# A change to a kernel

A Trainium2 kernel in Tile. Each change is traced through the code before it is run; then its result is given, and at the end why.

## The inputs

From the reference program:

~~~python
D_MODEL = 1024
BATCH = 1
SEQ = 256
DEPTH = 2
GRID_W = 64
CTX_LEN = 256
HEAD_DIM = 64
ROPE_BASE = 10000.0
Q_BLOCK = 128
NORM_EPS = 1e-6
LN_EPS = 1e-5
CONV_CH = D_MODEL // 2
CONV_WIDTH = 31
GQA_HEADS = (D_MODEL // 2) // HEAD_DIM
GQA_KV_HEADS = GQA_HEADS // 4
GQA_GROUP = GQA_HEADS // GQA_KV_HEADS
GQA_Q_W = GQA_HEADS * HEAD_DIM
GQA_KV_W = GQA_KV_HEADS * HEAD_DIM
EVEN_IN = 2 * CONV_CH + GQA_Q_W + 2 * GQA_KV_W
EVEN_MIX = CONV_CH + GQA_Q_W
DIFF_HEADS = D_MODEL // (2 * HEAD_DIM)
DIFF_V_DIM = 2 * HEAD_DIM
DIFF_QK_W = DIFF_HEADS * 2 * HEAD_DIM
ODD_IN = 3 * DIFF_QK_W
FFN_DIM = (7 * D_MODEL) // 2
N_EXPERTS = 8
TOP_K = 2
N_EVEN = (DEPTH + 1) // 2
N_ODD = DEPTH // 2
kernel_name = 'hybrid_conv_gqa_diffattn_moe_dit'
_drawn_inputs = setup_inputs
def setup_inputs(seed: int = 0) -> dict:
    key = jax.random.key(seed)
    ks = iter(jax.random.split(key, 32))
    f32 = jnp.float32
    D, F = D_MODEL, FFN_DIM
    def nrm(shape, scale):
        return jax.random.normal(next(ks), shape, f32) * scale
    def gain(shape):
        return 1.0 + nrm(shape, 0.02)
    return {
        'x': nrm((BATCH, SEQ, D), 1.0),
        'c': nrm((BATCH, D), 1.0),
        'ctx': nrm((BATCH, CTX_LEN, D), 1.0),
        'c_ctx': nrm((D,), 1.0),
        'ada_w': nrm((DEPTH, D, 6 * D), 0.5 * D ** -0.5),
        'ada_b': nrm((DEPTH, 6 * D), 0.02),
        'norm1_g': gain((DEPTH, D)),
        'norm2_g': gain((DEPTH, D)),
        'ev_w_in': nrm((N_EVEN, D, EVEN_IN), D ** -0.5),
        'ev_conv_w': nrm((N_EVEN, CONV_WIDTH, CONV_CH), CONV_WIDTH ** -0.5),
        'ev_ln_g': gain((N_EVEN, CONV_CH)),
        'ev_ln_b': nrm((N_EVEN, CONV_CH), 0.02),
        'ev_q_norm_g': gain((N_EVEN, HEAD_DIM)),
        'ev_k_norm_g': gain((N_EVEN, HEAD_DIM)),
        'ev_w_out': nrm((N_EVEN, EVEN_MIX, D), EVEN_MIX ** -0.5),
        'ev_ffn_wg': nrm((N_EVEN, D, F), D ** -0.5),
        'ev_ffn_wu': nrm((N_EVEN, D, F), D ** -0.5),
        'ev_ffn_wd': nrm((N_EVEN, F, D), F ** -0.5),
        'od_w_in': nrm((N_ODD, D, ODD_IN), D ** -0.5),
        'od_lam': nrm((N_ODD, 4, HEAD_DIM), 0.1),
        'od_subln_g': gain((N_ODD, DIFF_V_DIM)),
        'od_w_out': nrm((N_ODD, DIFF_HEADS * DIFF_V_DIM, D), (DIFF_HEADS * DIFF_V_DIM) ** -0.5),
        'od_router_w': nrm((N_ODD, D, N_EXPERTS), D ** -0.5),
        'od_moe_wg': nrm((N_ODD, N_EXPERTS, D, F), D ** -0.5),
        'od_moe_wu': nrm((N_ODD, N_EXPERTS, D, F), D ** -0.5),
        'od_moe_wd': nrm((N_ODD, N_EXPERTS, F, D), F ** -0.5),
        'final_norm_g': gain((D,)),
    }
def setup_inputs(seed=0):
    import zlib
    import numpy as np
    out = dict(_drawn_inputs(seed))
    spreads = {}
    factors = {'norm1_g': 5.401,
     'norm2_g': 3.923,
     'ev_ln_g': 8.0,
     'ev_ln_b': 8.0,
     'ev_q_norm_g': 8.0,
     'ev_k_norm_g': 8.0,
     'od_lam': 3.533,
     'od_subln_g': 8.0,
     'final_norm_g': 2.783}
    for name, (base, spread) in spreads.items():
        noise = np.random.default_rng([zlib.crc32(name.encode()), seed]).standard_normal(out[name].shape)
        drawn = base * np.exp(spread * noise) if base else spread * noise
        out[name] = __import__('jax').numpy.asarray(drawn.astype(out[name].dtype))
    for name, factor in factors.items():
        out[name] = (out[name] * factor).astype(out[name].dtype)
    return out
~~~

## The kernel

This version passes the check below. Parts that the changes do not touch are left out, as marked.

~~~python
import math
from contextlib import ExitStack
import numpy as np
import concourse.bass as bass
import concourse.tile as tile
from concourse import mybir
from concourse.masks import make_identity
F32 = mybir.dt.float32
F32R = mybir.dt.float32r
I32 = mybir.dt.int32
AF = mybir.ActivationFunctionType
OP = mybir.AluOpType
# ... lines 13 to 17 left out
class Stream:
    def __init__(self, nc, pool, source, order, raw):
# ... lines 20 to 23 left out
        self.tiles, self.left, self.parts = {}, {}, {}
        self.free = [(f"whi{i}", f"wlo{i}") for i in range(4)]
        self.home = set(self.free)
        self.slot = {}
        self.pending = []
        if order is not None:
# ... lines 30 to 32 left out
    def start(self):
        if self.order is not None:
# ... lines 35 to 41 left out
    def more_raw(self, slots):
        self.rawfree += slots
        self.start()
    def load(self, key):
        t = self.rawfree.pop(0)
        src = self.source(key)
        self.nc.sync.dma_start(t.rearrange("p (a b) -> p a b", a=src.shape[1]), src)
        self.tiles[key] = t
        self.left[key] = 2
    def pump(self):
        while self.next_dma < len(self.dmas):
# ... lines 53 to 56 left out
    def used(self, key, n=1):
        self.left[key] -= n
        if self.left[key] == 0:
            self.rawfree.append(self.tiles[key])
        if self.order is not None:
            self.pump()
    def raw(self, key):
        self.log.append(("n", key))
        if self.order is None and key not in self.tiles:
# ... lines 66 to 68 left out
    def split(self, key, half):
# ... lines 70 to 72 left out
        tags = self.free.pop(0)
        hi = self.pool.tile([128, 1024], F32R, name="whi", tag=tags[0], bufs=1)
        lo = self.pool.tile([128, 1024], F32R, name="wlo", tag=tags[1], bufs=1)
        self.nc.scalar.copy(hi, src)
        self.parts[key, half] = (hi, lo)
        self.slot[key, half] = tags
        self.pending.append((key, src, hi, lo))
    def low(self):
        while self.pending:
            key, src, hi, lo = self.pending.pop(0)
            self.nc.vector.tensor_tensor(lo, src, hi.bitcast(F32), op=OP.subtract)
            self.used(key)
    def step(self, n=1):
        if self.order is None:
            return
        self.low()
        while n > 0 and self.free and self.next_split < len(self.splits):
            key, half = self.splits[self.next_split]
            if key not in self.tiles:
                return
            self.split(key, half)
            self.next_split += 1
            n -= 1
    def get(self, key, half):
        self.log.append(("s", key, half))
        if self.order is None:
# ... lines 99 to 102 left out
        else:
            while (key, half) not in self.parts:
# ... lines 105 to 109 left out
        if any(r[2] is self.parts[key, half][0] for r in self.pending):
            self.low()
        return self.parts[key, half]
    def done(self, key, *halves):
        for h in halves:
            self.parts.pop((key, h))
            tags = self.slot.pop((key, h))
            if tags in self.home:
                self.free.append(tags)
def build(nc, tc, a, out, order, dbg=None, stop=None):
    ctx = ExitStack()
    pool = ctx.enter_context(tc.tile_pool(name="sb", bufs=1))
    psum = ctx.enter_context(tc.tile_pool(name="ps", bufs=1, space=bass.MemoryType.PSUM))
    ctx.enter_context(tc.manual_schedule())
    def T(shape, name, dt=F32, tag=None, bufs=1):
        return pool.tile(shape, dt, name=name, tag=tag or name, bufs=bufs)
    PB = {"mm": 4, "tr": 2, "av": 1, "ad": 1}
    def PS(tag, shape=None):
        t = psum.tile([128, 512], F32, name=tag, tag=tag, bufs=PB[tag])
        return t
    def W(name="w", n=512):
        t = pool.tile([128, 640], F32, name=name, tag="w", bufs=3)
        return t[:, :n]
# ... lines 133 to 140 left out
    def parts(hi, lo, src):
        nc.scalar.copy(hi, src)
        nc.vector.tensor_tensor(lo, src, hi.bitcast(F32), op=OP.subtract)
    kview = lambda ap, n: ap.rearrange("(k p) n -> p k n", p=128)
    def source(key):
        kind = key[0]
        if kind == "ada":
# ... lines 148 to 164 left out
        if kind == "odin":
            c0 = key[1] * 1024 + key[2] * 256
            return a["od_w_in"][0][:, c0:c0 + 256].rearrange("(k p) n -> p k n", p=128)
# ... lines 168 to 174 left out
    ws = Stream(nc, pool, source, order, raws)
    cst = T([128, 272], "cst")
    rows = W("rows", 128)[0:24]
    prm = W("prm", 128)
# ... lines 179 to 197 left out
    cwn = T([31, 512], "cwn", tag="cA", )
# ... lines 199 to 224 left out
    zero = W("zero")
# ... lines 226 to 239 left out
    def ada(l, m, native):
        t = T([128, 8, 2], f"mod{l}{m}")
        for cb in range(4):
            key = ("ada", l, m * 4 + cb)
            if cb % 2 == 0:
                ps = PS("ad")
            o = ps[:, (cb % 2) * 256:(cb % 2) * 256 + 256]
            if native:
                r = ws.raw(key).rearrange("p (k n) -> p k n", k=8)
                for k in range(8):
                    mm(o[0:2], s32[:, k, :], r[:, k, :], start=k == 0, stop=k == 7)
                    if k == 3:
                        yield
                ws.used(key, 2)
            else:
                for h in range(2):
                    un = [x.rearrange("p (k n) -> p k n", k=4) for x in ws.get(key, h)]
                    for k in range(4):
                        for q in range(2):
                            mm(o, s4[:, h * 4 + k, :], un[q][:, k, :], start=h == 0 and k == 0 and q == 0,
                               stop=h == 1 and k == 3 and q == 1)
                    ws.done(key, h)
                    ws.step()
                    if h == 0:
                        yield
            if cb % 2 == 0:
                yield
                continue
            nr = 2 if native else 4
            row = W("row")
            nc.scalar.copy(row[0:nr], ps[0:nr])
            yield
            ps = PS("ad")
            for j in range(4):
                tr(ps[:, j * nr:(j + 1) * nr], row[0:nr, j * 128:(j + 1) * 128])
            j0 = (cb // 2) * 4
            b0 = l * 48 + m * 8 + j0
            bias = prmT[:, b0:b0 + 4].unsqueeze(2).to_broadcast([128, 4, 2])
            if native:
                nc.vector.tensor_tensor(t[:, j0:j0 + 4], ps[:, 0:8].rearrange("p (j s) -> p j s", j=4), bias, op=OP.add)
            else:
                nc.vector.tensor_reduce(t[:, j0:j0 + 4], ps[:, 0:16].rearrange("p (j h s) -> p j s h", j=4, h=2),
                                        op=OP.add, axis=AX.X)
                nc.vector.tensor_tensor(t[:, j0:j0 + 4], t[:, j0:j0 + 4], bias, op=OP.add)
            yield
        mod[l, m] = t
    def run(g, n=10 ** 9):
        for _ in range(n):
            try:
                next(g)
            except StopIteration:
                return False
        return True
    def norm_cols(l, which):
        g = prmT[:, 96 + 16 * which + 8 * l:96 + 16 * which + 8 * l + 8].unsqueeze(2).to_broadcast([128, 8, 2])
        A = T([128, 8, 2], f"nA{l}{which}")
        nc.vector.scalar_tensor_tensor(A, mod[l, 1 + 3 * which], 1.0, g, op0=OP.add, op1=OP.mult)
        return A, mod[l, 3 * which]
    def gates(l, m, ns, g):
        for s in range(ns):
            for h in range(2):
                p = PS("tr")
# ... lines 302 to 308 stand in the diff
        nc.vector.tensor_scalar(v, src, scale, eps, op0=OP.mult, op1=OP.add)
        r = SM(n, "r")
        nc.gpsimd.tensor_tensor(r, v, mhalf[:, :n], op=OP.pow)
        return r
    def rms_rows(ts, xn):
        for i, t in enumerate(ts):
            ss = SM(1, "ss")
            nc.scalar.activation(xn[i], X[t], AF.Square, accum_out=ss)
            r = powm(ss, 1, 1.0 / D, 1e-6)
            nc.vector.tensor_scalar(xn[i], X[t], r, None, op0=OP.mult)
            yield
# ... lines 320 to 326 stand in the diff
        for k in range(8):
# ... lines 328 to 334 stand in the diff
                                        op1=OP.add)
            yield k, h
            if hi is not None:
                if prev is not None:
                    parts(hi[:, k - 1, :], lo[:, k - 1, :], prev)
                prev = h
        if hi is not None:
            parts(hi[:, 7, :], lo[:, 7, :], prev)
    def new_h(name):
        return (T([128, 8, 512], name + "hi", F32R, tag="hThi"), T([128, 8, 512], name + "lo", F32R, tag="hTlo"))
    xn = xn_tiles(4)
    run(ada(0, 1, False))
    a00, rr = ada(0, 0, False), rms_rows(range(4), xn)
    for i in range(100):
        more = run(a00, 2)
        if i >= 1:
            run(rr, 1)
        if not more:
            break
    run(rr)
    hT = new_h("hT")
    for _ in norm_T(xn, norm_cols(0, 0), *hT):
        ws.step()
    dump("hT0", hT[0].bitcast(F32))
    if stop == "norm1":
        ctx.close()
        return ws
    ypad = T([128, 4, 2, 286], "ypad", tag="cA")
    for j in range(4):
        nc.gpsimd.memset(ypad[:, j, :, 0:15], 0.0)
        nc.gpsimd.memset(ypad[:, j, :, 271:286], 0.0)
    def ag(col, banks):
        for i in range(4):
# ... lines 368 to 374 left out
            ws.step()
    ba = [PS("mm") for _ in range(4)]
    ag(0, ba)
    for j in range(4):
        nc.scalar.copy(ypad[:, j, :, 15:271], ba[j].rearrange("p (s n) -> p s n", s=2))
    bg = [PS("tr"), PS("tr"), PS("av"), PS("ad")]
    ag(1, bg)
    for j in range(4):
        sg = W("sg")
        nc.scalar.activation(sg, bg[j], AF.Sigmoid)
        y = ypad[:, j, :, 15:271]
        nc.vector.tensor_tensor(y, y, sg.rearrange("p (s n) -> p s n", s=2), op=OP.mult)
    dump("ypad", ypad)
    cacc = T([128, 4, 2, 256], "cacc", tag="cB")
    NP = 20
    cpool = {}
    def conv_v():
        for j in range(4):
            nc.vector.tensor_scalar(cacc[:, j], ypad[:, j, :, 0:256], cw[:, j, 0:1], None, op0=OP.mult)
            yield
            for w in range(1, 31 - NP):
                nc.vector.scalar_tensor_tensor(cacc[:, j], ypad[:, j, :, w:w + 256], cw[:, j, w:w + 1], cacc[:, j],
                                               op0=OP.mult, op1=OP.add)
                yield
            while (j, "done") not in cpool:
                run(convp, 1)
            nc.vector.tensor_tensor(cacc[:, j], cacc[:, j], cpool[j].rearrange("p (s n) -> p s n", s=2), op=OP.add)
            yield
    def conv_p():
# ... lines 404 to 415 left out
        for i, (j, w) in enumerate(todo):
            if i + 1 < len(todo):
                product(i + 1)
            if w > 31 - NP:
                nc.gpsimd.tensor_tensor(cpool[j], cpool[j], prod.pop(i), op=OP.add)
# ... lines 421 to 427 left out
    for i, g in enumerate((gq, gk)):
        for t in range(2):
            nc.gpsimd.tensor_tensor(CG[:, i, t], ropc[:, 0, t], g, op=OP.mult)
# ... lines 431 to 433 left out
            for h in range(2):
                nc.gpsimd.tensor_tensor(ov[:, :, h, :], sv[:, :, h, :], gv[:, :, 1 - h, :], op=OP.mult)
    def rope(o, x, cos, sin, nh, tmp):
        x3 = x.rearrange("p (h d) -> p h d", d=64)
        o3 = o.rearrange("p (h d) -> p h d", d=64)
        t5 = tmp.rearrange("p (h x f i) -> p h x f i", h=nh, x=2, f=2)
        x5 = x.rearrange("p (h x f i) -> p h x f i", h=nh, x=2, f=2)
        s4_ = sin.rearrange("p (x f i) -> p x f i", x=2, f=2)
        for f in range(2):
            sb = s4_[:, :, f, :].unsqueeze(1).to_broadcast([128, nh, 2, 16])
            nc.vector.tensor_tensor(t5[:, :, :, f, :], x5[:, :, :, 1 - f, :], sb, op=OP.mult)
        nc.vector.tensor_tensor(o3, x3, cos.unsqueeze(1).to_broadcast([128, nh, 64]), op=OP.mult)
        nc.vector.tensor_tensor(o, o, tmp, op=OP.add)
# ... lines 447 to 457 left out
    def rope_or_gain(t, i, nh, src, r, dst, tmp):
        n = nh * 64
        xq = W("qn", n)
        nc.vector.tensor_tensor(heads(xq), heads(src), r.unsqueeze(2).to_broadcast([128, nh, 64]), op=OP.mult)
        if t < 2:
            rope(dst, xq, CG[:, i, t], SG[:, i, t], nh, tmp)
        else:
            nc.vector.tensor_tensor(heads(dst), heads(xq), (gq, gk)[i].unsqueeze(1).to_broadcast([128, nh, 64]),
                                    op=OP.mult)
# ... lines 467 to 486 left out
    def q_evac(t):
        sq = W("sq")
# ... lines 489 to 503 left out
    ws.step()
    kv_proj(1)
    krs[0] = kv_evac(0)
    kv_proj(2)
    ws.step()
    krs[1] = kv_evac(1)
    kv_proj(3)
    ws.done(("win", 3, 0), 0, 1)
    bq = [PS("mm") for _ in range(4)]
    un = [[t.rearrange("p (k n) -> p k n", k=2) for t in ws.get(("win", 2, i // 2), i % 2)] for i in range(4)]
    krs[2] = kv_evac(2)
    krs[3] = kv_evac(3)
    for t in range(4):
        for k in range(8):
            mm3(bq[t], [x[:, k, t * 128:(t + 1) * 128] for x in hT], [x[:, k % 2, :] for x in un[k // 2]],
                k == 0, k == 7)
        qrs[t] = q_evac(t) if t < 3 else None
        if t < 2:
            for i in (2 * t, 2 * t + 1):
                kv_T(i, krs.pop(i), PS("av"))
        else:
            q_T(t - 2, qrs.pop(t - 2), PS("tr"))
        run(convp, 3)
    for i in range(4):
        ws.done(("win", 2, i // 2), i % 2)
    def q_last():
        qrs[3] = q_evac(3)
        yield
        q_T(2, qrs.pop(2), PS("tr"))
        yield
        yield
        yield
        q_T(3, qrs.pop(3), PS("tr"))
        yield
# ... lines 538 to 544 stand in the diff
                n -= 1
            else:
                fillers.pop(0)
    def row_max(sc):
        mx = SM(1, "mx")
        nc.vector.tensor_reduce(mx, sc, op=OP.max, axis=AX.X)
        nm = SM(1, "nm")
        nc.vector.tensor_scalar(nm, mx, -0.125, None, op0=OP.mult)
        return nm
    def row_exp(sc, nm):
        pt = pool.tile([128, 512], F32, name="p", tag="p", bufs=4)[:, :sc.shape[1]]
        sm = SM(1, "sum")
        nc.scalar.activation(pt, sc, AF.Exp, bias=nm, scale=0.125, accum_out=sm)
        return pt, sm
    units = [(t, h) for t in range(4) for h in range(8)]
    def ev_A(i):
        t, h = units[i]
        g, rs = h // 4, slice((h % 2) * 64, (h % 2) * 64 + 64)
        nk = 512 if t < 2 else 256
        sc = PS("mm")[:, :nk]
        q = [qT[q][g][rs, (h // 2) % 2, t * 128:(t + 1) * 128] for q in range(2)]
        k = [kT[q][rs, g, 512 - nk:512] for q in range(2)]
        mm3(sc, q, k, True, True)
        st[i] = (sc, row_max(sc))
    def ev_exp(i):
        st[i] = row_exp(*st[i])
    def ev_B(i):
        pt, sm = st[i]
        r = SM(1, "rc")
        nc.vector.reciprocal(r, sm)
        nc.vector.tensor_scalar(pt, pt, r, None, op0=OP.mult)
    def ev_C(i):
        pt, _ = st.pop(i)
# ... lines 578 to 584 left out
        hi, lo = [x[:, 0:nk // 128, s * 128:(s + 1) * 128] for x in st["t", u]]
        src = p[:, :nk].rearrange("p (b n) -> p b n", n=128)
        nc.scalar.copy(hi, src)
        return lambda: nc.vector.tensor_tensor(lo, src, hi.bitcast(F32), op=OP.subtract)
    av = {}
    def ev_D(u):
        t, h = units[2 * u]
        j = h // 2
        hl = st.pop(("t", u))
        nb = 4 if t < 2 else 2
        if j % 2 == 0:
            av[0] = PS("av")
        o = av[0][:, (j % 2) * 256:(j % 2) * 256 + 256]
# ... lines 598 to 601 left out
        if j % 2 == 1:
            for s in range(2):
                rs = slice(s * 64, s * 64 + 64)
                src = av[0].rearrange("p (j s n) -> p s j n", j=2, s=2)[rs, s]
# ... lines 606 to 608 left out
    def conv_ln():
        yn[0] = T([128, 4, 512], "yn", tag="cA")
        for t in range(4):
# ... lines 612 to 619 left out
            nc.vector.tensor_scalar(yn[0][:, t], p, mv[:, 0:1], r, op0=OP.subtract, op1=OP.mult)
            yield
    def conv_silu():
        for j in range(4):
# ... lines 624 to 626 left out
            cs = W("cs")
# ... lines 628 to 631 left out
    n = len(units)
    for i in range(3):
        ev_A(i)
        ev_exp(i)
        run(qlast, 1)
        fill(1)
    ev_B(0)
    ev_B(1)
    for i in range(n + 2):
        if i + 3 < n:
            ev_A(i + 3)
        run(qlast, 1)
        low = ev_C(i) if i < n else None
        if i + 3 < n:
            ev_exp(i + 3)
        if i + 2 < n:
            ev_B(i + 2)
        ws.low()
        run(convg, 2)
        if low:
            low()
        run(convp, 3)
        if i >= 3 and i % 2 == 1:
            ev_D((i - 3) // 2)
        fill(1)
        if i >= 20:
            run(convg)
            run(lng, 1)
        ws.step()
    dump("qT", qT[0][0].bitcast(F32))
    dump("kT", kT[0].bitcast(F32))
# ... lines 663 to 677 stand in the diff
            un = [t.rearrange("p (k n) -> p k n", k=2) for t in ws.get(("wout", 0, half_, kk // 2), kk % 2)]
            for t in range(4):
                for kt in range(2):
                    k = kk * 2 + kt
                    mm3(bo[t], [x[:, k, t * 128:(t + 1) * 128] for x in cat], [x[:, kt, :] for x in un],
                        i == 0 and kt == 0, i == 3 and kt == 1)
            ws.done(("wout", 0, half_, kk // 2), kk % 2)
            ws.step()
# ... lines 686 to 710 stand in the diff
        b = {}
        hi = lo = None
        if c < 14:
            hi = pool.tile([128, 2, 512], F32R, name="hidhi", tag=f"b{c % 2}", bufs=1)
            lo = pool.tile([128, 2, 512], F32R, name="hidlo", tag=f"b{2 + c % 2}", bufs=1)
            hid[c] = (hi, lo)
            sg = {}
            for kind in ("fg", "fu"):
                un = [[t.rearrange("p (k n) -> p k n", k=4) for t in ws.get((kind, c), h)] for h in range(2)]
                for j in range(2):
                    p = PS("mm")
                    for k in range(8):
                        mm3(p, [t[:, k % 4, j * 128:(j + 1) * 128] for t in un[k // 4]],
                            [t[:, k, :] for t in h2], k == 0, k == 7)
                    if j == 1:
                        ws.done((kind, c), 0, 1)
                    if kind == "fg":
                        sg[j] = pool.tile([128, 512], F32, name="silu", tag=("pthi", "ptlo")[j], bufs=2)
                        nc.scalar.activation(sg[j], p, AF.Silu)
                    else:
                        nc.vector.tensor_tensor(sg[j], p, sg[j], op=OP.mult)
# ... lines 732 to 738 stand in the diff
            hl = hid.pop(c - 1)
            un = [ws.get(("fd", c - 1), h) for h in range(2)]
            i = 0
            for t in range(4):
                for o in range(2):
                    p = PS(("tr", "tr", "av")[i % 3])
                    for f in range(2):
                        mm3(p, [x[:, f, t * 128:(t + 1) * 128] for x in hl],
                            [x[:, o * 512:(o + 1) * 512] for x in un[f]], f == 0, f == 1)
                    residual(t, o * 512, o * 512 + 512, p, g, nc.vector if c == 14 else None)
# ... lines 749 to 761 stand in the diff
        dump(f"x2_{t}", X[t])
# ... lines 763 to 770 stand in the diff
    lamb = W("lamb", 256)
    dq(lamb, bass.AP(tensor=a["od_lam"].tensor, offset=a["od_lam"].offset, ap=[[0, 128], [1, 256]]))
    lt = W("lt", 128)
    lr = SM(2, "lr")
    for i in range(2):
        nc.vector.tensor_tensor(lt[:, 64 * i:64 * i + 64], lamb[:, 128 * i:128 * i + 64],
                                lamb[:, 128 * i + 64:128 * i + 128], op=OP.mult)
    nc.vector.tensor_reduce(lr, lt.rearrange("p (i n) -> p i n", i=2), op=OP.add, axis=AX.X)
    le = SM(2, "le")
    nc.scalar.activation(le, lr, AF.Exp)
    nlam = T([128, 1], "nlam")
    nc.vector.tensor_tensor(nlam, le[:, 1:2], le[:, 0:1], op=OP.subtract)
    nc.vector.tensor_scalar(nlam, nlam, -LAM_INIT, None, op0=OP.add)
    gl = bc(a["od_subln_g"], 128, "gl")
    nc.vector.tensor_scalar(gl, gl, 1.0 - LAM_INIT, None, op0=OP.mult)
    qall = T([128, 2, 2, 512], "qall", F32R, tag="cA")
    ocl = T([128, 8, 256], "ocl", F32R, tag="cB")
    och = [T([128, 4, 256], f"och{i}", F32R, tag=f"x{2 + i}") for i in range(2)]
    kv1 = {}
    pend = []
    def late(age):
        while pend and pend[0][0] <= age:
            pend.pop(0)[1]()
    tick = [0]
    def proj1(g):
        q = [qall[:, g % 2, i] for i in range(2)]
        k = [T([128, 2, 512], f"k1{i}", F32R, tag=f"b{(g % 2) * 2 + i}") for i in range(2)]
        v = [T([128, 4, 256], f"v1{i}", F32R, tag=f"b{4 + (g % 2) * 2 + i}") for i in range(2)]
        kv1[g] = (q, k, v)
        def turn(w, r, t0):
            p = PS("tr")
# ... lines 802 to 809 left out
        for w, nt in ((0, 2), (1, 4), (2, 4)):
            un = [[t.rearrange("p (k n) -> p k n", k=4) for t in ws.get(("odin", w, g), h)] for h in range(2)]
            for t in range(nt):
# ... lines 813 to 820 left out
                ws.step()
                tick[0] += 1
                if t % 2 == 1:
# ... lines 824 to 826 left out
                    else:
                        r = W("r")
                        if t0 == 0:
                            tmp = W("rt")
                            for i in range(2):
                                sl = slice(i * 256, i * 256 + 256)
                                rope(r[:, sl], b[:, sl], ropc[:, 0, i], ropc[:, 1, i], 4, tmp[:, sl])
                        else:
                            nc.scalar.copy(r, b)
                        pend.append((tick[0] + (2 if t0 == 0 else 1), lambda w=w, r=r, t0=t0: turn(w, r, t0)))
                yield
                late(tick[0])
    def att1(g):
        q, k, v = kv1.pop(g)
# ... lines 841 to 850 left out
        def B(i):
            p0, m0 = s1.pop(i)
            p1, m1 = s1.pop(i + 1)
# ... lines 854 to 856 left out
            nc.vector.tensor_tensor(r[:, 1:2], r[:, 1:2], nlam, op=OP.mult)
            nc.gpsimd.tensor_scalar(p0, p0, r[:, 0:1], 0.0, op0=OP.mult, op1=OP.add)
            nc.vector.scalar_tensor_tensor(p0, p1, r[:, 1:2], p0, op0=OP.mult, op1=OP.add)
            s1["a", i // 2] = p0
        def C(j):
            at = s1.pop(("a", j))
# ... lines 863 to 865 left out
            hi = pool.tile([128, 512], F32R, name="pthi", tag="pthi", bufs=2)
            lo = pool.tile([128, 512], F32R, name="ptlo", tag="ptlo", bufs=2)
            parts(hi, lo, p)
            s1["t", j] = (hi, lo)
        ob = {}
        def Dd(j):
            h, t, _ = un[2 * j]
            hl = s1.pop(("t", j))
            if j == 0:
                ob[0] = PS("av")
# ... lines 876 to 884 left out
        A(3)
        yield
        for j in range(4):
            C(j)
            if j + 1 < 4:
                B(2 * j + 2)
            if 2 * j + 4 < 8:
                A(2 * j + 4)
                A(2 * j + 5)
            yield
            Dd(j)
            yield
        o4 = ob[0].rearrange("p (j n) -> p j n", j=4)
        sq = W("osq")
        nc.scalar.activation(sq, ob[0], AF.Square)
        ss = SM(4, "oss")
        nc.vector.tensor_reduce(ss, sq.rearrange("p (j n) -> p j n", j=4), op=OP.add, axis=AX.X)
        r = powm(ss, 4, 1.0 / 128, 1e-6)
        on = W("on")
        for j in range(4):
            nc.vector.scalar_tensor_tensor(on[:, j * 128:(j + 1) * 128], ob[0][:, j * 128:(j + 1) * 128], r[:, j:j + 1],
                                           gl, op0=OP.mult, op1=OP.mult)
        yield
        yield
        p = PS("tr")
        for j in range(4):
            h, t, _ = un[2 * j]
            tr(p[:, h * 256 + t * 128:h * 256 + t * 128 + 128], on[:, j * 128:(j + 1) * 128])
        pv = p.rearrange("p (h n) -> p h n", h=2)
        h0 = g * 2
# ... lines 915 to 937 stand in the diff
        for i in range(4):
            un = [t.rearrange("p (k n) -> p k n", k=2) for t in ws.get(("wout", 1, half_, i // 2), i % 2)]
            for t in range(2):
                for kt in range(2):
                    k = i * 2 + kt
                    mm3(bo[t], [och[k // 4][:, k % 4, t * 128:(t + 1) * 128], ocl[:, k, t * 128:(t + 1) * 128]],
# ... lines 944 to 970 stand in the diff
    def best(src, n):
        v = T([128, 2], f"v{n}")
        nc.vector.tensor_reduce(v, src, op=OP.max, axis=AX.X)
        e = T([128, 2, 8], f"eq{n}")
        nc.vector.tensor_tensor(e, src, v.unsqueeze(2).to_broadcast([128, 2, 8]), op=OP.is_equal)
        nc.vector.tensor_tensor(e, e, revb, op=OP.mult)
        m = T([128, 2], f"mr{n}")
        nc.vector.tensor_reduce(m, e, op=OP.max, axis=AX.X)
        nc.vector.tensor_tensor(e, revb, m.unsqueeze(2).to_broadcast([128, 2, 8]), op=OP.is_equal)
        return v, e
    v1, o1 = best(L, 1)
    L2 = T([128, 2, 8], "L2")
    nc.vector.scalar_tensor_tensor(L2, o1, -3.0e38, L, op0=OP.mult, op1=OP.add)
    v2, o2 = best(L2, 2)
    e2 = T([128, 2], "e2")
    nc.vector.tensor_tensor(e2, v2, v1, op=OP.subtract)
    nc.scalar.activation(e2, e2, AF.Exp)
    w1 = T([128, 2], "w1")
    nc.vector.tensor_scalar(w1, e2, 1.0, None, op0=OP.add)
    nc.vector.reciprocal(w1, w1)
    nc.vector.tensor_tensor(e2, e2, w1, op=OP.mult)
    comb = T([128, 2, 8], "comb")
    ctmp = T([128, 2, 8], "ctmp")
    nc.vector.tensor_tensor(comb, o1, w1.unsqueeze(2).to_broadcast([128, 2, 8]), op=OP.mult)
    nc.vector.tensor_tensor(ctmp, o2, e2.unsqueeze(2).to_broadcast([128, 2, 8]), op=OP.mult)
    nc.vector.tensor_tensor(comb, comb, ctmp, op=OP.add)
    mask = T([128, 2, 8], "mask")
    ones = pool.tile([128, 512], F32, name="ones", tag="p", bufs=4)[:, 0:128]
    nc.vector.memset(ones, 1.0)
    nc.vector.tensor_tensor(mask, o1, o2, op=OP.add)
    pp = PS("av")
# ... lines 1002 to 1014 left out
    ya = [T([128, 1024], f"ya{t}", tag=f"x{2 + t}") for t in range(2)]
    hFp = T([128, 2, 2, 512], "hF", F32R, tag="cB")
    def one_hot(poscol, maskcol, tag):
        S = T([128, 2, 128], "S", F32R, tag=tag)
        for t in range(2):
            nc.vector.tensor_scalar(S[:, t], iota, poscol(t), maskcol(t), op0=OP.is_equal, op1=OP.mult)
# ... lines 1021 to 1026 left out
    def rows_of(S, q, hh):
# ... lines 1028 to 1034 left out
        for k in range(4):
            kk = q * 4 + k
            nc.scalar.activation(hh[:, k], p[:, k * 128:(k + 1) * 128], AF.Identity, scale=AB[0][:, kk, 0:1],
                                 bias=AB[1][:, kk, 0:1])
    xg, PTs = {}, {}
    PTb = T([128, 2, 256], "PTb", F32R, tag="b7")
    def gather(e):
# ... lines 1042 to 1045 left out
        hi = T([128, 8, 128], "xghi", F32R, tag=f"b{e % 2}")
        lo = T([128, 8, 128], "xglo", F32R, tag=f"b{2 + e % 2}")
        yield
        for q in range(2):
            hh = W("hg").rearrange("p (k n) -> p k n", k=4)
            rows_of(S, q, hh)
            yield
            parts(hi[:, q * 4:q * 4 + 4], lo[:, q * 4:q * 4 + 4], hh)
        xg[e] = (hi, lo)
# ... lines 1055 to 1057 left out
    def moe_up(i):
        e, c = steps[i]
        b = []
        for kind in ("g", "u"):
            p = PS("mm")
            b.append(p)
            for q in range(4):
# ... lines 1065 to 1069 left out
                ws.step()
            if kind == "g":
                side()
        sg = W("sg2")
        nc.scalar.activation(sg, b[0], AF.Silu)
        nc.vector.tensor_tensor(sg, b[1], sg, op=OP.mult)
# ... lines 1076 to 1082 left out
        parts(hl[0], hl[1], p)
        hF[i] = hl
    def moe_down(i):
        e, c = steps[i]
        if c == 0:
            acc[e] = (PS("av"), PS("ad"))
        hl = hF.pop(i)
        for f in range(4):
            un = ws.get(("d", e, c, f // 2), f % 2)
            for o in range(2):
                mm3(acc[e][o], [x[:, f * 128:(f + 1) * 128] for x in hl], [x[:, o * 512:(o + 1) * 512] for x in un],
                    c == 0 and f == 0, c == 6 and f == 3)
            ws.done(("d", e, c, f // 2), f % 2)
            ws.step()
            if f == 1:
                side()
        if c == 6:
            hi = T([128, 1024], "ohi", F32R, tag="b4")
            lo = T([128, 1024], "olo", F32R, tag="b5")
            for o in range(2):
                parts(hi[:, o * 512:(o + 1) * 512], lo[:, o * 512:(o + 1) * 512], acc[e][o])
            outp[e] = (hi, lo)
    def combine(hl, PT, col, first):
        for t in range(2):
            for o in range(2):
                p = PS("tr")
                for q in range(2):
                    mm(p, PT[:, t * 128:(t + 1) * 128], hl[q][:, o * 512:(o + 1) * 512], start=q == 0, stop=q == 1)
                y = ya[t][:, o * 512:(o + 1) * 512]
                if first:
                    nc.vector.tensor_scalar(y, p, col(t), None, op0=OP.mult)
# ... lines 1114 to 1120 stand in the diff
    def side():
        while jobs and not run(jobs[0], 1):
            jobs.pop(0)
    n = len(steps)
    for i in range(n + 1):
        if i < n:
            e, c = steps[i]
            if c == 1 and e > 0:
                jobs.append(combine(outp.pop(e - 1), PTs.pop(e - 1), lambda t, e=e: comb[:, t, e - 1:e], e == 1))
            if c == 3 and e + 1 < NE:
                jobs.append(gather(e + 1))
            sg = moe_up(i)
        if i >= 1:
            moe_down(i - 1)
        if i < n:
            moe_t(i, sg)
    e = NE - 1
    run(combine(outp.pop(e), PTs.pop(e), lambda t: comb[:, t, e:e + 1], False))
    cnt = nc.values_load(cint[0:1, 0:1], min_val=0, max_val=256)
    ecol = T([128, 1], "ecol")
    nc.vector.memset(ecol, 0.0)
    with tc.If(cnt > 128):
        with tc.For_i(0, NE, 1) as ei:
            oh = T([128, 8], "oh")
            nc.vector.tensor_scalar(oh, iota8, ecol, None, op0=OP.is_equal)
            cols = {}
            for nm, src in (("pos", pos), ("mask", mask), ("comb", comb)):
                x = T([128, 2, 8], "x_" + nm, tag="L2")
                nc.vector.tensor_tensor(x, src, oh.unsqueeze(1).to_broadcast([128, 2, 8]), op=OP.mult)
                y = T([128, 2], "y_" + nm)
                nc.vector.tensor_reduce(y, x, op=OP.add, axis=AX.X)
# ... lines 1152 to 1156 left out
            hh = T([128, 8, 128], "hg2", tag="b6")
            for q in range(2):
                rows_of(S, q, hh[:, q * 4:q * 4 + 4])
            ac = (PS("av"), PS("ad"))
            def wsrc(name, r0, r1, c0, c1):
                w = a[name][0]
                return w[bass.ds(ei, 1), r0:r1, c0:c1].rearrange("o (k p) n -> p (o k) n", p=128)
            rot = [0]
            def rawt(name, r0, r1, c0, c1):
                s = wsrc(name, r0, r1, c0, c1)
# ... lines 1167 to 1171 left out
            for c in range(7):
                b = []
                for nm in ("od_moe_wg", "od_moe_wu"):
                    p = PS("mm")
                    b.append(p)
                    for q in range(2):
                        w = rawt(nm, q * 512, q * 512 + 512, c * 512, c * 512 + 512)
                        for k in range(4):
                            mm(p, hh[:, q * 4 + k], w[:, k, :], start=q == 0 and k == 0, stop=q == 1 and k == 3)
                sg = W("sg3")
                nc.scalar.activation(sg, b[0], AF.Silu)
                nc.vector.tensor_tensor(sg, b[1], sg, op=OP.mult)
                p = PS("tr")
                for f in range(4):
                    tr(p[:, f * 128:(f + 1) * 128], sg[:, f * 128:(f + 1) * 128])
                hf = W("hf3")
                nc.vector.tensor_copy(hf, p)
                for q in range(2):
                    w = rawt("od_moe_wd", c * 512 + q * 256, c * 512 + q * 256 + 256, 0, 1024)
                    for f in range(2):
                        ff = q * 2 + f
                        for o in range(2):
                            mm(ac[o], hf[:, ff * 128:(ff + 1) * 128], w[:, f, o * 512:(o + 1) * 512],
                               start=c == 0 and ff == 0, stop=c == 6 and ff == 3)
            hi = T([128, 1024], "ohi", F32R, tag="b4")
            lo = T([128, 1024], "olo", F32R, tag="b5")
            for o in range(2):
                parts(hi[:, o * 512:(o + 1) * 512], lo[:, o * 512:(o + 1) * 512], ac[o])
            run(combine((hi, lo), PT, lambda t: cols["comb"][:, t:t + 1], False))
            nc.vector.tensor_scalar(ecol, ecol, 1.0, None, op0=OP.add)
    for t in range(2):
# ... lines 1203 to 1212 stand in the diff
        r = powm(ss, 1, 1.0 / D, 1e-6)
        nc.vector.scalar_tensor_tensor(ya[t], X[t], r, fg, op0=OP.mult, op1=OP.mult)
        nc.sync.dma_start(out[0, t * 128:(t + 1) * 128], ya[t])
    ctx.close()
    return ws
_INS = ['x', 'c', 'ctx', 'c_ctx', 'ada_w', 'ada_b', 'norm1_g', 'norm2_g', 'ev_w_in', 'ev_conv_w', 'ev_ln_g',
        'ev_ln_b', 'ev_q_norm_g', 'ev_k_norm_g', 'ev_w_out', 'ev_ffn_wg', 'ev_ffn_wu', 'ev_ffn_wd', 'od_w_in',
        'od_lam', 'od_subln_g', 'od_w_out', 'od_router_w', 'od_moe_wg', 'od_moe_wu', 'od_moe_wd', 'final_norm_g']
def constants():
    cst = np.zeros((128, 272), np.float32)
    i = np.arange(128)
    cst[:, 0:128] = i[:, None] < i[None, :]
    cst[:, 128:256] = i
    cst[:, 256:264] = 8 - np.arange(8)
    cst[:, 264:272] = np.arange(8)
    tok = np.arange(256)
    inv = np.float32(10000.0) ** (-np.arange(16, dtype=np.float32) / np.float32(16))
    ang = np.stack([(tok // 64).astype(np.float32)[:, None] * inv, (tok % 64).astype(np.float32)[:, None] * inv], 1)
    cos, sin = np.cos(ang), np.sin(ang)
    C = np.stack([cos, cos], 2).reshape(256, 64)
    S = np.stack([-sin, sin], 2).reshape(256, 64)
    rope = np.stack([C, S], 0).reshape(2, 2, 128, 64).transpose(2, 0, 1, 3)
    return {"cst": cst, "rope": np.ascontiguousarray(rope, dtype=np.float32)}
def make(arrays, order, dbg=None, stop=None):
    import concourse.bacc as bacc
    nc = bacc.Bacc("TRN2", target_bir_lowering=False, num_devices=1)
    aps = {n: nc.dram_tensor(f"in_{n}_dram", v.shape, mybir.dt.from_np(v.dtype), kind="ExternalInput").ap()
           for n, v in arrays.items()}
    out = nc.dram_tensor("out_0_dram", (1, 256, 1024), F32, kind="ExternalOutput").ap()
    with tile.TileContext(nc) as tc:
        ws = build(nc, tc, aps, out, order, (lambda n, t: dbg(nc, n, t)) if dbg else None, stop)
# ... lines 1244 to 1252 left out
~~~

## The check

Each version is built for the chip and then run in the instruction-level simulator with its race detector on. The run must end, and the outputs must be finite and agree with the reference within bounds. A version can fail by a data race, a semaphore race, a deadlock, NaN or inf, wrong values, a read of memory that it has not written, or a refusal by the build. The simulator fills memory that was never written with NaN and refuses most reads of bytes that still belong to an earlier tile. Tile gives a tile its slot at its first write; tiles of one tag take their slots in the order in which the code first writes them, while other ready work may be reordered; a deadlock over slots is found when the kernel is built.

## Change 1, to the kernel above

~~~diff
--- before.py
+++ after.py
@@ -302,7 +302,7 @@
                 for j in range(4):
                     c = mod[l, m][:, h * 4 + j, s:s + 1]
                     mm(p[:, j * 128:(j + 1) * 128], c.to_broadcast([128, 128]), ident, start=True, stop=True)
-                nc.scalar.copy(g[:, s, h * 512:(h + 1) * 512], p)
+                nc.scalar.copy(g[s][:, h * 512:(h + 1) * 512], p)
                 yield
     def powm(src, n, scale, eps):
         v = SM(n, "v")
@@ -320,7 +320,7 @@
     def xn_tiles(n):
         c = [T([128, 2, 1024], "xnA", tag="cA")] + ([T([128, 2, 1024], "xnB", tag="cB")] if n > 2 else [])
         return [c[i // 2][:, i % 2, :] for i in range(n)]
-    def norm_T(xn, AB, hi, lo):
+    def norm_T(xn, AB, hi, lo, dst=None):
         A, B = AB
         n = len(xn)
         prev = None
@@ -328,7 +328,7 @@
             p = [PS("mm") for _ in range(n // 2)]
             for t in range(n):
                 tr(p[t // 2][:, (t % 2) * 128:(t % 2) * 128 + 128], xn[t][:, k * 128:(k + 1) * 128])
-            h = W("h", n * 128)
+            h = W("h", n * 128) if dst is None else dst[:, k]
             nc.scalar.activation(h[:, 0:256], p[0][:, 0:256], AF.Identity, scale=A[:, k, 0:1], bias=B[:, k, 0:1])
             if n > 2:
                 nc.vector.tensor_scalar(h[:, 256:512], p[1][:, 0:256], A[:, k, 1:2], B[:, k, 1:2], op0=OP.mult,
@@ -538,7 +538,7 @@
     qlast = q_last()
     cat = new_h("cat")
     st = {}
-    fillers = [ada(0, 2, True), ada(0, 4, True), ada(0, 3, True)]
+    fillers = [ada(0, 2, True), ada(0, 4, True), ada(0, 3, True), ada(0, 5, True)]
     def fill(n):
         while n > 0 and fillers:
             if run(fillers[0], 1):
@@ -663,15 +663,16 @@
     dump("cathi", cat[0].bitcast(F32))
     run(convg)
     run(lng)
-    fill(10 ** 6)
     sil = conv_silu()
     def residual(t, c0, c1, ps, g, eng=None):
         tmp = pool.tile([128, 512], F32, name="tmp", tag="p", bufs=4)
-        nc.vector.tensor_tensor(tmp, ps, g[:, t // 2, c0:c1], op=OP.mult)
+        nc.vector.tensor_tensor(tmp, ps, g[t // 2][:, c0:c1], op=OP.mult)
         (eng or nc.gpsimd).tensor_tensor(X[t][:, c0:c1], X[t][:, c0:c1], tmp, op=OP.add)
     X[:] = load_x()
-    g = T([128, 2, 1024], "gate2", tag="cB")
+    g = [T([128, 1024], f"gate2{i}", tag=f"b{i}") for i in range(2)]
     gg = gates(0, 2, 2, g)
+    run(sil, 1)
+    rr = None
     for half_ in range(2):
         bo = [PS("mm") for _ in range(4)]
         for i, kk in enumerate((2, 3, 0, 1)):
@@ -686,25 +687,28 @@
             run(sil, 2)
             if half_ == 0 and i >= 1:
                 run(gg, 2)
+        if half_:
+            run(sil)
+            xn = xn_tiles(4)
+            rr = rms_rows(range(4), xn)
         for t in range(4):
             residual(t, half_ * 512, half_ * 512 + 512, bo[t], g, nc.vector if half_ else None)
+            if half_:
+                run(rr, 1)
     dump("cat", cat[0].bitcast(F32))
     for t in range(4):
         dump(f"x1_{t}", X[t])
     if stop == "mix0":
         ctx.close()
         return ws
-    xn = xn_tiles(4)
-    run(rms_rows(range(4), xn))
-    fillers += [ada(0, 5, True)]
     fill(10 ** 6)
     h2 = new_h("h2")
     for _ in norm_T(xn, norm_cols(0, 1), *h2):
         ws.step()
-    g = T([128, 2, 1024], "gate5", tag="cA")
-    fillers += [ada(1, m, False) for m in (1, 0)]
+    g = [T([128, 1024], f"gate5{i}", tag=f"b{5 + 2 * i}") for i in range(2)]
+    fillers += [ada(1, m, False) for m in (1, 0, 2)]
     gg = gates(0, 5, 2, g)
-    extra = [("b4", "b6"), ("b5", "b7")]
+    extra = [("b4", "b6")]
     ws.more(extra)
     hid = {}
     def ffn_chunk(c):
@@ -732,7 +736,7 @@
                         parts(hi[:, j, :], lo[:, j, :], sg[j])
                     if c == 0:
                         run(gg, 1)
-                    else:
+                    elif j == 0:
                         fill(1)
                     ws.step(1 + j)
         if c >= 1:
@@ -749,13 +753,18 @@
                     i += 1
                     if i in (2, 4):
                         ws.step()
-                    if i == 6:
+                    if i == 6 and c % 2:
                         fill(1)
+                if c == 14:
+                    run(rr, 1)
             ws.done(("fd", c - 1), 0, 1)
             ws.step(2)
     for c in range(15):
         if c == 13:
             ws.fewer(extra)
+        if c == 14:
+            xn = xn_tiles(4)
+            rr = rms_rows(range(4), xn)
         ffn_chunk(c)
     fill(10 ** 6)
     for t in range(4):
@@ -763,8 +772,9 @@
     if stop == "ffn0":
         ctx.close()
         return ws
-    xn = xn_tiles(4)
-    run(rms_rows(range(4), xn))
+    run(rr)
+    fillers += [ada(1, m, True) for m in (4, 3)]
+    fill(4)
     h3 = new_h("h3")
     for _ in norm_T(xn, norm_cols(1, 0), *h3):
         ws.step()
@@ -915,23 +925,31 @@
         parts(och[h0 // 4][:, h0 % 4:h0 % 4 + 2, :], ocl[:, h0:h0 + 2, :], pv)
         yield
     run(proj1(0))
+    atts = []
+    def att_step(n):
+        while n > 0 and atts:
+            if run(atts[0], 1):
+                n -= 1
+            else:
+                atts.pop(0)
     for g in range(4):
-        ag_ = att1(g)
+        atts.append(att1(g))
         if g < 3:
             pg = proj1(g + 1)
-            alive = True
-            while alive:
-                alive = run(pg, 1)
-                run(ag_, 1)
-            run(ag_)
-        else:
-            fillers += [ada(1, m, False) for m in (2, 4, 3)]
-            while run(ag_, 1):
-                fill(2)
+            i = 0
+            while run(pg, 1):
+                att_step(2 if i % 3 == 2 else 1)
+                i += 1
+    rawx = T([128, 2, 2048], "rawx", tag="hTlo")
+    nc.gpsimd.memset(rawx[:, 0, 0:1], 0.0)
+    ws.more_raw([rawx[:, i] for i in range(2)])
+    while atts:
+        att_step(1)
+        fill(1)
     fill(10 ** 6)
     for i in range(2):
         dump(f"och{i}", och[i].bitcast(F32))
-    g = T([128, 2, 1024], "gate2b", tag="cA")
+    g = [T([128, 1024], "gate2b", tag="b0")]
     run(gates(1, 2, 1, g))
     for half_ in range(2):
         bo = [PS("mm") for _ in range(2)]
@@ -944,27 +962,33 @@
                         [x[:, kt, :] for x in un], k == 0, k == 7)
             ws.done(("wout", 1, half_, i // 2), i % 2)
             ws.step()
+        if half_:
+            xn = xn_tiles(2)
+            rr = rms_rows(range(2), xn)
         for t in range(2):
-            residual(t, half_ * 512, half_ * 512 + 512, bo[t], g)
+            residual(t, half_ * 512, half_ * 512 + 512, bo[t], g, nc.vector if half_ else None)
+            if half_:
+                run(rr, 1)
     for t in range(2):
         dump(f"x3_{t}", X[t])
     if stop == "mix1":
         ctx.close()
         return ws
-    xn = xn_tiles(2)
-    run(rms_rows(range(2), xn))
+    run(rr)
+    fillers += [ada(1, 5, True)]
+    fill(2)
+    AB = norm_cols(1, 1)
+    lg = PS("av")
+    ht = T([128, 8, 256], "ht", tag="cB")
+    for k, h in norm_T(xn, AB, None, None, ht):
+        pass
     nhl = T([128, 2, 2, 1024], "nhl", F32R, tag="hThi")
     for t in range(2):
         parts(nhl[:, 0, t], nhl[:, 1, t], xn[t])
-    AB = norm_cols(1, 1)
-    lg = PS("av")
-    hs = {}
-    ht = T([128, 8, 256], "ht", tag="cB")
-    for k, h in norm_T(xn, AB, None, None):
-        nc.vector.tensor_copy(ht[:, k], h)
     for t in range(2):
         for k in range(8):
             mm(lg[:, t * 8:t * 8 + 8], ht[:, k, t * 128:(t + 1) * 128], rw[:, k, :], start=k == 0, stop=k == 7)
+    fill(4)
     L = T([128, 2, 8], "L")
     nc.vector.tensor_copy(L, lg[:, 0:16].rearrange("p (t e) -> p t e", t=2))
     revb = rev.unsqueeze(1).to_broadcast([128, 2, 8])
@@ -1114,7 +1138,7 @@
                 else:
                     nc.vector.scalar_tensor_tensor(y, p, col(t), y, op0=OP.mult, op1=OP.add)
                 yield
-    fillers += [ada(1, 5, False)]
+    ws.step(4)
     fill(10 ** 6)
     run(gather(0))
     jobs = []
@@ -1203,10 +1227,10 @@
         dump(f"ya_{t}", ya[t])
     fg = T([128, 1024], "fg", tag="b7")
     dq(fg, bass.AP(tensor=a["final_norm_g"].tensor, offset=a["final_norm_g"].offset, ap=[[0, 128], [1, 1024]]))
-    g = T([128, 2, 1024], "gate5b", tag="cA")
+    g = [T([128, 1024], "gate5b", tag="b6")]
     run(gates(1, 5, 1, g))
     for t in range(2):
-        nc.vector.tensor_tensor(ya[t], ya[t], g[:, 0], op=OP.mult)
+        nc.vector.tensor_tensor(ya[t], ya[t], g[0], op=OP.mult)
         nc.vector.tensor_tensor(X[t], X[t], ya[t], op=OP.add)
         ss = SM(1, "fss")
         nc.scalar.activation(ya[t], X[t], AF.Square, accum_out=ss)
~~~

### Trace

1. Hunks in order.
- `gates`, `residual`: gate indexed `g[s][:, ...]`, `g[t // 2][:, c0:c1]`.
- `norm_T`: optional `dst`.
- `fillers` gains `ada(0, 5, True)`; `fill(10 ** 6)` before `conv_silu` removed.
- gate2 moves from cB to b0, b1; `run(sil, 1)` added.
- Even out-projection: `xn_tiles(4)` (cA, cB) and `rms_rows` move between the residuals of half 1.
- gate5 moves from cA to b5, b7; `extra` shrinks to (b4, b6); `ada(1, 2, False)` joins the FFN fillers.
- FFN fills thinned; `xn`, `rr` created at c == 14.
- `ada(1, 4/3, True)` queued, `fill(4)` before h3.
- Attention rescheduled by `att_step`; `rawx` on hTlo given to the stream.
- gate2b moves to b0.
- Odd out-projection: `xn_tiles(2)` on cA inside half 1.
- `ada(1, 5, True)`, `fill(2)`; `norm_T` writes `ht`; `nhl` later; `fill(4)` before `L`.
- `ws.step(4)`; gate5b moves to b6.

2. Removed `fill(10 ** 6)`. A native `ada` yields 2, 3, 2, 3 times for cb 0..3 plus the closing pairs: cb even gives 2 (k == 3, end), cb odd gives 3 (k == 3, row, end), 10 in all. Fills before the residual: 3 + (32 + 2) = 37. Generators (0,2), (0,4), (0,3) take 30 and are exhausted, so `mod[0, 2]` exists for `gates(0, 2, ...)`. `ada(0, 5)` takes 7: five for cb 0, 1, two for cb 2. It pauses with an "ad" tile whose columns 0:256 are written. "ad" has one slot. Does anything take "ad" before it resumes? The out-projection uses `PS("mm")`, `gates` uses "tr"; the bodies of `conv_ln` and `conv_silu` are partly left out. The printed lines take no "ad" before the later `fill(10 ** 6)`, which also sets `mod[0, 5]` ahead of `gates(0, 5, ...)`.

3. gate2 on b0, b1. Shape [128, 1024] fp32 is 4096 bytes, equal to `hidhi` [128, 2, 512]. `gg` runs 2 at i = 1, 2 of half 0, giving the four copies before the first `residual`. The earlier owners of b0, b1 are left out; attention ends at `ev_D(15)` (i = 33), before these writes. The next owner, `hidhi` at c = 0, 1, is written after the last residual reads the gate.

4. Even `xn`. `run(sil)` exhausts the readers of `yn` (cA) before `xnA` is written; cB held `cacc`, read out by `run(lng)`, and no longer holds the gate. Each `run(rr, 1)` follows `residual(t, 512, 1024, ...)`, so row t reads a finished `X[t]`; four calls write four rows, with the yield after the write. Half 1 has kk = 0, 1 needing `cat` from `sil`, complete since half 0.

5. FFN gate and fills. `run(gg, 1)` fires 4 times at c == 0 (two kinds, two j), covering s = 0, 1 and h = 0, 1, before the residuals in chunk 1. b5 and b7 have left `extra`, so the stream cannot take them. Non-native `ada` yields 2 + 3 + 2 + 3 = 10; three make 30. Fills: 13 chunks × 2 = 26, plus odd c in 1..13 = 7, total 33, and `fill(10 ** 6)` follows. At c == 14, cA and cB are free of gates; `run(rr, 1)` stands after both `o` halves of row t, in the last chunk, so `X[t]` is final.

6. `fill(4)` before h3. It runs `ada(1, 4)` through cb 0 (2 yields) and cb 1 up to `nc.scalar.copy(row[0:nr], ps[0:nr])` and its yield (4th). The generator now holds `row = W("row")`, tag "w", `bufs=3`, written and not yet read. Its readers are the `tr(ps[:, j * nr:...], row[...])` after the yield. The next `fill` is in `while atts:`, after `norm_T`, `proj1(0..3)` and most of attention. Can "w" run on two slots meanwhile? A tag's `bufs` slots form a free pool, so `row` pins one and two remain.

7. `norm_T` for h3 with two slots. h0 is written, h1 is written, `parts(..., prev)` reads h0, h2 takes that slot. Two live tiles at most: it proceeds.

8. `proj1` with two slots. For w = 0, t = 1: `r` and `tmp` are both live, filling the two. `r` stays until `turn` at tick + 2. With tick 2 at t = 1, the due age is 4. w = 1: t = 0 gives tick 3, `late(3)` does nothing; t = 1 gives tick 4, and `r = W("r")`, `tmp = W("rt")` are taken before the `yield` and `late(4)`. Live tiles: the pending q `r`, the new `tmp`, the new `r`, and `row`: four for three slots. In `rope`, `t5` (tmp) is written first and takes the slot freed by the earlier tmp; then `o3` (new `r`) needs a slot. Does it get one? The q `r` is released when `turn(0, ...)` reads it. `turn` starts with `PS("tr")`; its body is left out, but it reads an SBUF `r` into a "tr" bank, work that need not depend on the blocked vector write. `tc.manual_schedule()` is entered, and how far it pins program order is not printed. If vector order is pinned and `turn` has its read of `r` on the tensor engine, the tensor queue reaches `turn` without the blocked vector instruction: the matmuls for t = 1 precede it, and no tensor work lies between. So q `r` is released and the vector write proceeds. The suspicion weakens here for g = 0.

9. Later groups interleave `att1`, which takes `W("osq")` and `W("on")`; `on` lives across two yields until `tr` reads it. Under the new `att_step`, att1(g) may spill into `proj1(g + 2)`: it has about 12 yields (3 after `on`, 8 in the loop, at least 1 before) and receives 10 + 3 = 13 steps per group, so drift is small. Its tail (`on` written near step 9 to 11) meets the w = 2 trips, ticks 7 to 10, where the k `r` (t0 = 2, due one tick after tick 6) is turned right after tick 7's `yield`. With any drift, `on` pending plus `r` and `tmp` plus `row` need four slots, with the release again on the tensor queue. A cycle needs tensor work ahead of that release to depend on the blocked write. In the tail: `sq` and `on` follow each other, `sq` dead before `on`. No certain cycle shows, but the margin fell from three slots to two.

10. "ad" during attention: the tile was read by the `row` copy, so it is released; no hold.

11. `rawx`, 16384 bytes, equals hTlo (8 × 512 × 4). The memset is its first write, after `proj1(3)`, the last reader of h3. Halves are [128, 2048], loaded whole by DMA. No later printed tile takes hTlo. `more_raw` already existed in the passing stream.

12. gate2b on b0 follows `k` of group 2, finished. `xnA` on cA follows `qall`. `ht` on cB follows `ocl`, read out by the projection; it is a scalar-engine output in SBUF, [128, 256], n = 2. `fill(2)` leaves "ad" open for `ada(1, 5)`, `fill(4)` stops after cb 2's k == 3; `lg` is on "av". The final `fill(10 ** 6)` closes it before `moe_down` takes "ad". `nhl` on hThi follows h3.

13. gate5b on b6 follows `hg2` inside the `If`; the copy comes after the block, and `fg` is on b7.

14. Weighing. No data fault appears in the printed lines. The riskiest new access is `row` held across all of `proj1`; steps 7 and 8 find two slots enough, step 8 because `turn` releases `r` on the tensor queue. A slot deadlock at build is the possible failure. The forecast is a pass, with moderate confidence.

Verdict before the run: it passes the check (chance of passing: 60 in 100).

### Result

The version passed the check.

## Why change 1 passed

A near version deadlocked:

~~~text
DeadlockException: Deadlock detected!
Tile rawx_8605 (needed by I-8926, InstDMACopy from kernel.py::48) is waiting for a slot of tag 'hTlo' of pool 'sb' (bufs=1); all of that tag's slots are held by rawx_8604.
If the tiles on a line above must be live at the same time, raise bufs= for their tag or give some of them another tag.
  line 1271, in kernel: _, order = make(arrays, None)
  line 1264, in make: with tile.TileContext(nc) as tc:
~~~

From that version to this one:

~~~diff
--- before.py
+++ after.py
@@ -941,5 +941,7 @@
                 att_step(2 if i % 3 == 2 else 1)
                 i += 1
-    ws.more_raw([x for x in (T([128, 2, 2048], "rawx", tag="hTlo")[:, i] for i in range(2))])
+    rawx = T([128, 2, 2048], "rawx", tag="hTlo")
+    nc.gpsimd.memset(rawx[:, 0, 0:1], 0.0)
+    ws.more_raw([rawx[:, i] for i in range(2)])
     while atts:
         att_step(1)
~~~

The most fragile place is `rawx`, a tile on `hTlo`, a tag with one slot that h3's low half holds until `proj1(3)` has read it. `rawx` goes to the stream through `ws.more_raw`, whose `load` writes the halves only by `dma_start`, and only when the stream reaches a load.

In the near version the `T(..., "rawx", tag="hTlo")` call stood inside the generator body, so it ran once per `i`. That made two tiles of 16384 bytes (2 × 2048 × 4) on a tag with `bufs=1`. The message names them: rawx_8605, needed by the DMA I-8926, waits for the slot held by rawx_8604. The stream keeps both in `rawfree` and `used` returns each for further loads, so the first is not released before the second is needed.

The rule comes from the message: tiles that must be live together cannot share a one-slot tag. The call stack ends in `make(arrays, None)`, so the build stopped and gave no program.

The line that keeps this version right is the single `rawx = T([128, 2, 2048], ...)`, with `rawx[:, i]` as two views of one tile. The memset fixes the point of the first write; a version with one tile and no memset was not run, so whether the memset is needed is not shown.

On a chip. No chip run of this version is shown, and a pass in the simulator leaves that open.

The trace in hindsight. Step 11 covered the deciding tile: right size and owner order, but it never noted that both halves must come from one `T` call.

Step 2 is garbled, not false: "plus the closing pairs" adds nothing; the total 10 holds, as do 37 and the 33 of step 5.

Step 9 is not false at "about 12 yields (3 after `on`": the printed lines give 1 + 8 + 2 + 1 = 12, which holds, but "`on` written near step 9 to 11" is loose: at least nine yields precede it, so step 10 at the earliest, which lies inside that range.

Steps 2, 3, 8 and 9 rested in part on left-out lines or guesses. The pass settles the "w" slot doubt for the build.

To carry over. When views of a tile on a `bufs=1` tag are handed to a loader that keeps them all in rotation, check that the tile call runs once and not once per loop or generator element.
